# A change to a kernel

A Trainium2 kernel in Tile. Each change is traced through the code before it is run; then its result is given, and at the end why.

## The inputs

From the reference program:

~~~python
D_MODEL = 1024
BATCH = 1
SEQ = 2048
DEPTH = 2
N_EVEN = (DEPTH + 1) // 2
N_ODD = DEPTH // 2
DN_ALPHA = (2.0 * DEPTH) ** 0.25
DN_BETA = (8.0 * DEPTH) ** -0.25
RNN_WIDTH = D_MODEL // 2
RNN_HEADS = 8
RNN_HEAD_DIM = RNN_WIDTH // RNN_HEADS
CONV_WIDTH = 4
RG_C = 8.0
MLA_HEADS = 8
MLA_NOPE = 64
MLA_ROPE = 32
MLA_V = 64
MLA_Q_RANK = D_MODEL // 4
MLA_KV_RANK = D_MODEL // 8
MLA_WIDTH = MLA_HEADS * MLA_V
ROPE_THETA = 10000.0
Q_BLOCK = 128
AB_WIDTH = RNN_WIDTH + MLA_WIDTH
AB_IN = RNN_WIDTH + AB_WIDTH + MLA_Q_RANK + MLA_KV_RANK + MLA_ROPE
SSD_INNER = 2 * D_MODEL
SSD_HEAD_DIM = 64
SSD_HEADS = SSD_INNER // SSD_HEAD_DIM
SSD_GROUPS = 4
SSD_STATE = 128
SSD_CHUNK = 128
SSD_CONV_DIM = SSD_INNER + 2 * SSD_GROUPS * SSD_STATE
SSD_IN = SSD_INNER + SSD_CONV_DIM + SSD_HEADS
kernel_name = "hybrid_rglru_mla_ssd_deepnorm"
~~~

The reference program's inputs, by name, type and shape:

~~~text
x: float32 [1, 2048, 1024]
positions: int32 [1, 2048]
ab_w_in: float32 [1, 1024, 1952]
ab_conv_w: float32 [1, 4, 512]
ab_conv_b: float32 [1, 512]
ab_gate_a_w: float32 [1, 8, 64, 64]
ab_gate_a_b: float32 [1, 512]
ab_gate_x_w: float32 [1, 8, 64, 64]
ab_gate_x_b: float32 [1, 512]
ab_lambda: float32 [1, 512]
mla_q_norm: float32 [1, 256]
mla_kv_norm: float32 [1, 128]
mla_w_uq: float32 [1, 256, 768]
mla_w_ukv: float32 [1, 128, 1024]
ab_w_out: float32 [1, 1024, 1024]
ab_ln_g: float32 [1, 1024]
ab_ln_b: float32 [1, 1024]
ssd_w_in: float32 [1, 1024, 5152]
ssd_conv_w: float32 [1, 4, 3072]
ssd_conv_b: float32 [1, 3072]
ssd_dt_bias: float32 [1, 32]
ssd_a_log: float32 [1, 32]
ssd_d: float32 [1, 32]
ssd_norm: float32 [1, 2048]
ssd_w_out: float32 [1, 2048, 1024]
ssd_ln_g: float32 [1, 1024]
ssd_ln_b: float32 [1, 1024]
~~~

## The kernel

This version passes the check below. Parts that the changes do not touch are left out, as marked.

~~~python
import math
from contextlib import ExitStack
import concourse.bass as bass
import concourse.tile as tile
from concourse import mybir
F32 = mybir.dt.float32
F32R = mybir.dt.float32r
I32 = mybir.dt.int32
AF = mybir.ActivationFunctionType
ALU = mybir.AluOpType
AX = mybir.AxisListType
P = 128
SEQ = 2048
DM = 1024
CH = 512
NCH = SEQ // CH
KB = DM // P
NT = SEQ // P
ALPHA = (2.0 * 2) ** 0.25
NEG = -2.0 ** 100
SCALE = 96 ** -0.5
C_ID, C_TRI, C_ONE = 0, 128, 256
C_FREQ, C_PH, C_TURN = 384, 416, 448
# ... lines 24 to 30 stand in the diff
VB = 2
SP, F1, F2 = 4, 6, 3
VISITS = ([(t, (0,)) for t in range(F1 + F2)] + [(t, (1,)) for t in range(F1 + F2)]
          + [(t, (0, 1)) for t in range(F1 + F2, NT)])
XS = (2, 3, 6, 7, 8, 9, 4, 5, 0, 1)
class K:
    def __init__(self, tc, A, out, dbg=None):
        self.tc, self.nc, self.A, self.out, self.dbg = tc, tc.nc, A, out, dbg or {}
        self.defer = []
        self.unit = 0
    def later(self, lag, fn):
        self.defer.append((self.unit + lag, fn))
    def tick(self):
        self.unit += 1
        while True:
            due = [d for d in self.defer if d[0] <= self.unit]
            if not due:
                return
            d = due[0]
            self.defer.remove(d)
            d[1]()
    def flush(self):
        while self.defer:
            self.tick()
    def flush_of(self, *names):
        while True:
            due = sorted((d for d in self.defer if any(n in d[1].__qualname__ for n in names)), key=lambda d: d[0])
            if not due:
                return
            self.defer.remove(due[0])
            due[0][1]()
    def load_at(self, at, slot, src, lag=3, eng=None, rows=None):
        nc, box = self.nc, []
        eng = eng or (nc.vector, nc.gpsimd)
        def read():
            st = self.stp.tile([P, 1024], F32, tag="st", name="st")
            nc.sync.dma_start(out=st, in_=src)
            box.append(st)
        def split():
            dst = self.W[:, slot] if isinstance(slot, int) else slot
            hi, lo = dst[:, 0:1024], dst[:, 1024:2048]
            if rows is not None:
                for k in range(2):
                    h, w = slice(512 * k, 512 * k + 512), rows[:, k:k + 1]
                    nc.scalar.activation(out=hi[:, h], in_=box[0][:, h], func=AF.Copy, scale=w)
                    nc.vector.scalar_tensor_tensor(out=lo[:, h], in0=box[0][:, h], scalar=w, in1=hi[:, h].bitcast(F32),
                                                   op0=ALU.mult, op1=ALU.subtract)
                return
            if eng[0] is nc.vector:
                nc.scalar.copy(hi, box[0])
            else:
                nc.gpsimd.tensor_scalar(out=hi, in0=box[0], scalar1=1.0, scalar2=0.0, op0=ALU.mult, op1=ALU.add)
            for k in range(2):
                h = slice(512 * k, 512 * k + 512)
                self.lo(eng[k], lo[:, h], box[0][:, h], hi[:, h])
        self.later(at + lag, split)
        if at:
            self.later(at, read)
        else:
            read()
    def psum(self):
        return self.pp.tile([P, 512], F32, tag="ps", name="ps")
    def lo(self, eng, out, src, hi):
        eng.tensor_tensor(out=out, in0=src, in1=hi.bitcast(F32), op=ALU.subtract)
    def mm3(self, ps, terms):
        n = len(terms)
        for i, ((ah, al), (bh, bl)) in enumerate(terms):
            if i and i % 4 == 0:
                self.tick()
            self.nc.tensor.matmul(ps, ah, bh, start=(i == 0), stop=False)
            self.nc.tensor.matmul(ps, ah, bl, start=False, stop=False)
            self.nc.tensor.matmul(ps, al, bh, start=False, stop=(i == n - 1))
    def load_w(self, slot, src):
        nc = self.nc
        st = self.stp.tile([P, 1024], F32, tag="st", name="st")
        nc.sync.dma_start(out=st, in_=src)
        hi, lo = self.W[:, slot, 0:1024], self.W[:, slot, 1024:2048]
        nc.scalar.copy(hi, st)
        self.lo(nc.gpsimd, lo, st, hi)
    def ktile(self, idx):
# ... lines 111 to 113 left out
    def run(self):
        nc, tc, A = self.nc, self.tc, self.A
        with ExitStack() as ctx:
# ... lines 117 to 137 left out
            D["li"] = dp.tile([len(GROUPS), 512], F32, name="d_li")
# ... lines 139 to 181 left out
    def layer0(self):
# ... lines 183 to 205 left out
        with ExitStack() as c2:
            self.at = c2.enter_context(tc.tile_pool(name="at", bufs=1))
            self.prp = lambda: c2.enter_context(tc.tile_pool(name="pr", bufs=2))
# ... lines 209 to 362 left out
    def load_wc(self, s, at=1):
# ... lines 364 to 374 left out
        self.later(at + 2, split)
        self.later(at, read)
# ... lines 377 to 495 left out
    def qkv_begin(self):
# ... lines 497 to 513 left out
        def kunit(pr, c):
            ps = self.psum()
            self.mm3(ps, [((self.wkv[:, 0, pr * 128:pr * 128 + 128], self.wkv[:, 1, pr * 128:pr * 128 + 128]),
                           (cT[c][:, 0, 2], cT[c][:, 1, 2]))])
            def post():
# ... lines 519 to 521 left out
                nc.sync.dma_start(out=self.D["k"][pr, c].bitcast(F32), in_=hl.bitcast(F32))
            self.later(1, post)
        for kb in range(2):
# ... lines 525 to 534 left out
    def phase_qkv(self):
# ... lines 536 to 559 left out
        for n, (pr, c, e) in enumerate(GROUPS):
            if n < 8:
                self.attn_kv(n)
            qunit(2 * pr + e, c)
# ... lines 564 to 571 left out
    def load_k(self, pr, kc, e):
        r = slice(64 * e, 64 * e + 64)
        self.nc.sync.dma_start(out=self.ring[r, 4 * e + kc, :].bitcast(F32),
                               in_=self.D["k"][pr, kc, r].bitcast(F32).rearrange("p s n -> p (s n)"))
# ... lines 576 to 581 left out
    def load_q(self, n):
        pr, c, e = GROUPS[n]
        self.qst[n] = self.stp.tile([P, 512], F32, tag="st", name="st")
        self.nc.sync.dma_start(out=self.qst[n], in_=self.D["q"][2 * pr + e, c])
# ... lines 586 to 589 left out
    def phase_attn(self):
        nc, A, p, v = self.nc, self.A, self.at, self.nc.vector
        vv = self.W[:, 0:8, :].rearrange("p h (k n) -> p h k n", n=128)
        ring, D = self.ring, self.D
        N = len(GROUPS)
        im = self.im
        ptx = p.tile([P, 2, 1024], F32R, name="ptx")
        g, li, y = (p.tile([P, 512], F32, name=k) for k in ("g", "li", "y"))
        half = lambda e: slice(64 * e, 64 * e + 64)
        mx = [p.tile([P, 12], F32, name=f"mx{i}") for i in range(6)]
        sms = [p.tile([P, 8], F32, name=f"ls{i}") for i in range(4)]
        prp = self.prp()
        prob, sums, accs = {}, {}, {}
        ready, flow = [], []
        end = [lambda: None, lambda: None]
        def scores(n, i):
            pr, c, e = GROUPS[n]
            q = ring[:, 8 + n % 2, :]
            qh, ql = q[:, i * 128:i * 128 + 128], q[:, 512 + i * 128:512 + i * 128 + 128]
            m, banks = mx[(4 * n + i) % 6], {}
            nm = m[:, 4:5] if c else m[:, 0:1]
            if i == 0:
                sums[n] = sms[n % 4]
            ls = sums[n]
            def bank(kc):
                nw = 512 if kc < c else 128 * (i + 1)
                ps = self.psum()
                k = ring[:, 4 * e + kc, :]
                nc.tensor.matmul(ps[:, 0:nw], qh, k[:, 0:nw], start=True, stop=False)
                nc.tensor.matmul(ps[:, 0:nw], qh, k[:, 512:512 + nw], start=False, stop=False)
                nc.tensor.matmul(ps[:, 0:nw], ql, k[:, 0:nw], start=False, stop=kc < c)
                if kc == c:
                    nc.tensor.matmul(ps[:, nw - 128:nw], im[:, 0], im[:, 1], start=False, stop=True)
                v.tensor_reduce(out=m[:, kc:kc + 1], in_=ps[:, 0:nw], axis=AX.X, op=ALU.max, negate=True)
                banks[kc] = ps, nw
                if kc == 0:
                    if c:
                        v.tensor_reduce(out=nm, in_=m[:, 0:c + 1], axis=AX.X, op=ALU.min)
                    for b in range(c + 1):
                        self.later(b + EL, lambda b=b: expo(c - b))
            def expo(b):
                if n not in prob:
                    while ready and ready[0][0] < n - 1:
                        trans()
                    prob[n] = prp.tile([P, 7424], F32, tag="pr", name="pr")
                ps, nw = banks[b]
                o = 512 * c * i + 64 * i * (i + 1) + 512 * b
                acc = m[:, 6 + b:7 + b] if c else ls[:, i:i + 1]
                nc.scalar.activation(out=prob[n][:, o:o + nw], in_=ps[:, 0:nw], func=AF.Exp, bias=nm, accum_out=acc)
                if b == 0:
                    if i == 3:
                        ready.extend((n, kb) for kb in range(4 * c + 4))
                    self.later(1, total)
            def total():
                if c:
                    v.tensor_reduce(out=ls[:, i:i + 1], in_=m[:, 6:7 + c], axis=AX.X, op=ALU.add)
                if i == 3:
                    v.reciprocal(out=ls[:, 4:8], in_=ls[:, 0:4])
                    sums.pop(n)
                    self.later(1, lambda: nc.sync.dma_start(out=D["li"][n].rearrange("(i p) -> p i", p=P), in_=ls[:, 4:8]))
            return [lambda kc=kc: bank(kc) for kc in range(c, -1, -1)]
        def trans():
            n, kb = ready.pop(0)
            pr, c, e = GROUPS[n]
            i0 = max(0, kb - 4 * c)
            ps = self.psum()
            for i in range(i0, 4):
                o = 512 * c * i + 64 * i * (i + 1) + kb * 128
                nc.tensor.transpose(ps[:, i * 128:i * 128 + 128], prob[n][:, o:o + 128], self.ident)
            self.cnt += 1
            k = self.cnt % 6
            hl = self.W[:, 8 + k // 2, k % 2 * 1024:k % 2 * 1024 + 1024] if k < 4 else ptx[:, k - 4]
            hl = hl.rearrange("p (s n) -> p s n", s=2)
            w = slice(128 * i0, 512)
            self.later(TL, lambda: nc.scalar.copy(hl[:, 0, w], ps[:, w]))
            self.later(TL + 1, lambda: self.lo(v, hl[:, 1, w], ps[:, w], hl[:, 0, w]))
            flow.append((n, kb, hl, w))
            if kb == 4 * c + 3:
                prob[n] = None
            if len(flow) > LAG:
                pv()
            self.tick()
        def pv():
            n, kb, hl, w = flow.pop(0)
            pr, c, e = GROUPS[n]
# ... lines 675 to 681 stand in the diff
            acc = accs[n]
            for s in range(2):
                nc.tensor.matmul(acc[:, w], vv[:, 2 * pr + e, kb], hl[:, s, w],
                                 start=(kb == 0 and s == 0), stop=(kb == nkb - 1 and s == 1))
            if kb == nkb - 1:
                r, o = half(e), half(1 - e)
                def copy():
                    nc.scalar.copy(y[r], acc[o])
                def gate():
                    nc.gpsimd.tensor_tensor(out=g[r], in0=g[r], in1=li[r], op=ALU.mult)
                def add():
                    v.tensor_tensor(out=y[r], in0=y[r], in1=acc[r], op=ALU.add)
                    accs.pop(n)
                def fin():
                    nc.gpsimd.tensor_tensor(out=y[r], in0=y[r], in1=g[r], op=ALU.mult)
                def store():
                    nc.sync.dma_start(out=D["y0"][4 * c:4 * c + 4, r, 4 + pr, :].rearrange("t p n -> p t n"),
                                      in_=y[r].rearrange("p (t n) -> p t n", n=P))
                self.later(1, copy)
                self.later(2, add)
                left = [gate, fin, store]
                def upto(k):
# ... lines 704 to 710 stand in the diff
            su = [b for i in range(4) for b in scores(n, i)]
            for i, s in enumerate(su):
                s()
                self.tick()
                if i == 1 and n + 1 < N:
                    self.split_q(n + 1)
                if i == 2 and n + 2 < N:
                    self.load_q(n + 2)
                for _ in range(-(-len(ready) // (len(su) - i + SLACK))):
                    trans()
            if pr < 3:
                self.load_k(pr + 1, c, e)
            k = n - (N - 9)
            if 0 <= k < 6:
                self.load_at(0, k, A["wo0"][k], 7, (nc.gpsimd, nc.gpsimd))
        k, old, ws = 0, True, []
        def last_w(i):
            nc.scalar.copy(self.W[:, 6 + i, 0:1024], ws[i])
            self.lo(v, self.W[:, 6 + i, 1024:2048], ws[i], self.W[:, 6 + i, 0:1024])
        def read_w():
            for i in range(2):
                ws.append(self.stp.tile([P, 1024], F32, tag="st", name="st"))
                nc.sync.dma_start(out=ws[i], in_=A["wo0"][6 + i])
        todo = [(0, read_w), (1, lambda: [self.out0_load(tt) for tt in range(4)]),
                (6, lambda: self.out0_split(0)), (8, lambda: self.out0_split(1))]
        while ready or flow or any(d[1].__qualname__.endswith("expo") for d in self.defer):
            while todo and todo[0][0] <= k:
                todo.pop(0)[1]()
            if old and k > 3 and not any(x[0] < N - 1 for x in ready + flow):
                old = False
                self.later(2, lambda: last_w(0))
            k += 1
            if ready:
                trans()
            else:
                if flow:
                    pv()
                self.tick()
        for _, fn in todo:
            fn()
        if old:
            last_w(0)
        last_w(1)
        ps = self.out0_ps = [self.psum(), self.psum()]
        for hf in range(2):
            self.out0_mm(ps[hf], 0, hf, 0, 4)
            self.tick()
        for hf in range(2):
            self.out0_mm(ps[hf], 0, hf, 4, 8)
            self.tick()
    def out0_load(self, tt):
        self.nc.sync.dma_start(out=self.ring[:, 6 + tt % 4, :].bitcast(F32),
                               in_=self.D["y0"][tt].rearrange("p k n -> p (k n)"))
    def out0_split(self, tt):
        nc, r = self.nc, 2 * (tt % 3)
        src = self.ring[:, 6 + tt % 4, :].bitcast(F32)
        nc.scalar.copy(self.ring[:, r, :], src)
        for k, eng in enumerate((nc.vector, nc.gpsimd)):
            h = slice(512 * k, 512 * k + 512)
            self.lo(eng, self.ring[:, r + 1, h], src[:, h], self.ring[:, r, h])
    def out0_mm(self, ps, tt, half, k0, k1):
        r, n0 = 2 * (tt % 3), half * 512
        for kb in range(k0, k1):
            ah, al = (self.ring[:, r + s, kb * 128:kb * 128 + 128] for s in range(2))
            bh, bl = self.W[:, kb, n0:n0 + 512], self.W[:, kb, 1024 + n0:1536 + n0]
            self.nc.tensor.matmul(ps, ah, bh, start=(kb == 0), stop=False)
            self.nc.tensor.matmul(ps, ah, bl, start=False, stop=False)
            self.nc.tensor.matmul(ps, al, bh, start=False, stop=(kb == KB - 1))
    def phase_out0(self, p):
        nc, A, D = self.nc, self.A, self.D
        gb = p.tile([P, 2, DM], F32, name="gb", bufs=1)
        nc.sync.dma_start(out=gb, in_=A["ln0"].partition_broadcast(P))
        xs = {}
        def load_x(tt):
            x = p.tile([P, DM], F32, tag="x", name="x", bufs=4)
            nc.sync.dma_start(out=x, in_=A["x"][tt * P:tt * P + P, :])
            xs[tt] = x, p.tile([P, 20], F32, tag="bn", name="bn", bufs=4)
        def unit(tt, half):
            if tt == 0:
                ps = self.out0_ps[half]
# ... lines 791 to 854 left out
        for kb in range(KB):
# ... lines 856 to 913 left out
    def ssd_weights(self):
        A = self.A
        for s, at in ((6, 1), (7, 1), (8, 4), (9, 5), (0, 7), (1, 8), (2, 10), (3, 11)):
            self.load_at(at, self.wslot(s), A["w1"][0, s])
# ... lines 918 to 920 left out
        for kb in kbs:
            self.nc.sync.dma_start(out=self.xslot(n, kb).bitcast(F32),
                                   in_=self.D["x1T"][n % NCH, :, kb].bitcast(F32).rearrange("p s n -> p (s n)"))
    def phase_ssd(self, ctx):
# ... lines 925 to 1005 left out
        def step(n, j, t0):
# ... lines 1007 to 1082 left out
                    v.tensor_tensor(out=y, in0=y, in1=R["py"], op=ALU.add)
# ... lines 1084 to 1114 left out
            for at, fn in ((-4, prep), (-1, expo), (0, turn), (0, spread), (2, split), (4, products), (4, out), (5, products2), (5, state),
                           (6, norm), (8, scale), (10, back), (10, store), (12, write)):
                self.later(t0 + at, fn)
# ... lines 1118 to 1131 left out
        for n in range(N):
# ... lines 1133 to 1137 left out
            if c == NCH - 1 and g + 1 < 4:
                for s, at in ((4, 1), (5, 2), (6, 6), (7, 10), (8, 14), (0, 16), (1, 19), (2, 21), (3, 24), (9, 26)):
                    self.load_at(at, self.wslot(s), A["w1"][g + 1, s])
# ... lines 1141 to 1160 left out
    def out1_weights(self):
# ... lines 1162 to 1164 left out
        for k, (sl, at) in enumerate(((4, 5), (5, 8), (6, 9), (0, 12), (1, 13), (2, 15), (3, 16), (8, 18), (9, 19), (7, 21))):
            self.o1w[k] = self.W[:, sl]
            self.load_at(at, sl, self.A["wo1"][k], rows=self.nw[:, 2 * (k % 8):2 * (k % 8) + 2])
# ... lines 1168 to 1184 left out
        for kb in range(16):
# ... lines 1186 to 1360 left out
~~~

## The check

Each version is built for the chip and then run in the instruction-level simulator with its race detector on. The run must end, and the outputs must be finite and agree with the reference within bounds. A version can fail by a data race, a semaphore race, a deadlock, NaN or inf, wrong values, a read of memory that it has not written, or a refusal by the build. The simulator fills memory that was never written with NaN and refuses most reads of bytes that still belong to an earlier tile. Tile gives a tile its slot at its first write; tiles of one tag take their slots in the order in which the code first writes them, while other ready work may be reordered; a deadlock over slots is found when the kernel is built.

## Change 1, to the kernel above

~~~diff
--- before.py
+++ after.py
@@ -24,7 +24,7 @@
 NCST = 480
 V_CW, V_CB, V_BA, V_BX, V_LAM, V_QN, V_KN = 0, 16, 20, 24, 28, 32, 34
 NV0 = 35
-GROUPS = [(pr, c, e) for pr in range(4) for c in ((3, 1, 0, 2) if pr == 3 else (3, 2, 1, 0)) for e in range(2)]
+GROUPS = [(pr, c, e) for pr in range(4) for c in ((3, 0, 1, 2) if pr == 3 else (3, 2, 1, 0)) for e in range(2)]
 EL, TL, LAG, SLACK = 3, 1, 5, 4
 GL, GT, RT = 3, 3, 5
 DONE, AT, ST, LA = 3, 1, 2, 2
@@ -675,7 +675,7 @@
             nkb = 4 * c + 4
             if kb == 0:
                 accs[n] = self.psum()
-            if kb == max(0, nkb - 8):
+            if kb == max(3, nkb - 8):
                 end[e]()
                 nc.sync.dma_start(out=li[half(e)], in_=D["li"][n].partition_broadcast(64))
                 nc.sync.dma_start(out=g[half(e)], in_=D["sg"][pr, half(e), c * 512:c * 512 + 512])
@@ -704,7 +704,7 @@
                     while len(left) > k:
                         left.pop(0)()
                 end[e] = lambda: upto(0)
-                for at, k in ((4, 2), (6, 1), (10, 0)):
+                for at, k in ((4, 2), (6, 1), (10, 0)) if c else ((8, 2), (10, 1), (14, 0)):
                     self.later(at, lambda k=k: upto(k))
         for n in range(N):
             pr, c, e = GROUPS[n]
~~~

### Trace

1. Hunks.
- GROUPS: for pr 3 the order of c becomes 3,0,1,2. So n=24,25 are c=3, n=26,27 c=0, n=28,29 c=1 and n=30,31 c=2. It touches `prob`, `mx`, `sms`, the q slots and the W loads through n.
- `max(3, nkb - 8)`: the `li`/`g` loads and `end[e]()` move from kb 0 to kb 3 for c=0 and c=1. For c=2 and c=3 they stay at 4 and 8.
- Deferrals of `left`: for c=0 they become 8, 10, 14 ticks instead of 4, 6, 10.

2. K and q. `load_k(pr + 1, c, e)` runs only for pr<3, so after n=23 all eight pr-3 slices are in ring slots 0..7, and no pr-3 order overwrites one. `split_q(n+1)` writes slot 8+(n+1)%2, last read by the banks of n-1, which are already emitted. This closes.

3. Are `mx` tiles reused too early on the new step c=3 to c=0? Call the unit of the last bank of n=25 U. Its i=3 uses mx (100+3)%6=1. Exps fall at U+3..U+6 and `total` at U+7, reading columns 6..9. Index 1 returns at 4*27+1=109, at least six units later. That bank writes `m[:, 0:1]` only, and the c=3 bias is column 4. Index 0 (n=25, i=2) returns at 108, after its total. `sms[n % 4]` returns four groups later. No overlap.

4. `prob`, two slots. In n=25 the 16 tiles of n=24 become ready at i=4; one trans per unit leaves 4 at the end, with unit U+2. n=26: bank 0 at U+2 is due at U+5; one trans leaves 3; bank 1 at U+4 is due at U+7. At U+5 `expo` for i=0 enters `while ready and ready[0][0] < n - 1: trans()`. Its ticks reach U+7, where `expo` for i=1 is entered with 26 still absent from `prob`. The inner call empties n=24, makes a tile and writes columns 128:384; the outer call then assigns `prob[26]` again and writes 0:128. Does the transpose read unwritten bytes?

5. Slots: n=25 holds one, n=24 has given up the other. The inner tile takes it, loses its last accessor after one ACT write, and the outer tile can only take that same slot. So the bytes hold the right exps, and later ACT writes to the second tile precede the transposes. The same re-entry arises before the edit: n=3 (c=2) has one tile of n=1 left when its first exp is due, and the forced tick meets the next exp. An ownership refusal would already strike there, in a version stated to pass. This is the residual risk, not a new mechanism.

6. Does the re-entry reach `total` early at n=27, so that `ls[:, 0:4]` is inverted before column 0 is written? After step 4 the unit is U+8 with 16 ready. Three trans give U+11; n=26 i=2 ends at U+15 with 10; i=3 has its bank at U+15, ends at U+18 with 8 plus the 4 of n=26. Bank (27,0) at U+18 is due at U+21; two trans leave 6 of n=25. Those six are forced with no other n=27 bank emitted, so there is one tile and no nesting. Then i=1..3 follow in order. At n=26, `expo(26,3)` comes at U+18, after i=0. n=28's first exp finds n=26 drained. This closes.

7. `li`: for n=26 ready comes at U+18, `total` U+19, store U+20. The pv of kb 0 needs five further trans and kb 3 more, so the store precedes the load; Tile orders the DRAM pair.

8. `end[e]()`. n=28 at kb 3 forces whatever of n=26's `left` is still pending. Between lie eight pv calls, at least seven ticks, so `copy` (+1) and `add` (+2) are out before `fin`; the pops keep gate, fin, store in order. For c=0 itself kb 3 is the last block: the previous group is finished and `li` loaded before the new `copy`. n=27 after n=25 is likewise eight calls. Any `upto` call that comes later finds `left` shorter and does nothing.

9. Tail. `out0_load(0..3)` reads the c=0 rows, whose pr-3 stores are now forced by n=28 and 29 if still pending, earlier than before. `load_at` fills W 0..5 after n=23..28, while pr 3 uses `vv` 6 and 7. Staging overlap stays below about three tiles: wo slot 3 splits at U+25, inside the burst.

10. The burst of step 6 holds one score bank, accumulators and a few transpose banks, whose copies are emitted in the nested ticks; none waits for the held score.

11. Forecast: a pass. The riskiest access is the transpose of `prob[26]` after the double assignment; `bufs=2` puts both tiles in one slot. A refusal there would be the failure to expect otherwise.

Verdict before the run: it passes the check (chance of passing: 72 in 100).

### Result

The version passed the check. It also gave the right result on a Trainium2 chip.

## Why change 1 passed

A near version produced NaN or inf:

~~~text
NonfiniteError: d_y0_72 has 8192 nan elements, 6.25%
~~~

From that version to this one:

~~~diff
--- before.py
+++ after.py
@@ -25,5 +25,5 @@
 V_CW, V_CB, V_BA, V_BX, V_LAM, V_QN, V_KN = 0, 16, 20, 24, 28, 32, 34
 NV0 = 35
-GROUPS = [(pr, c, e) for pr in range(4) for c in ((3, 1, 0, 2) if pr == 3 else (3, 2, 1, 0)) for e in range(2)]
+GROUPS = [(pr, c, e) for pr in range(4) for c in ((3, 0, 1, 2) if pr == 3 else (3, 2, 1, 0)) for e in range(2)]
 EL, TL, LAG, SLACK = 3, 1, 5, 4
 GL, GT, RT = 3, 3, 5
~~~

The place most easily broken is the tail's `[self.out0_load(tt) for tt in range(4)]`, due at `k` 1. It reads all rows of the c=0 tiles of `D["y0"]`, so every `store` of c=0 must already be emitted. Tile orders accesses as the code issues them; a later store cannot feed an earlier load.

The near version has this change's delays but keeps c=0 in n=28 and 29. By the printed loops, n=30's twelve tiles become ready at i=3 of n=31, one goes per unit, and with `LAG` 5 the fifth transpose, at i=7, pops n=29's last block. From there to the load: one tick at i=7, two each for i=8 to 11, one at `k` 0, ten in all. The kernel's lag of 10 just fits; 14 does not, and n=31's `end[e]()` at kb 4 comes later still. For n=28, whose last block goes at i=3, the count is 18, enough. The message agrees: 8192 elements are 64 by 128, one half of one pr in one tile of 131072, likely n=29's.

With `(3, 0, 1, 2)`, c=0 is n=26 and 27, and `end[e]()` in n=28 and 29 at kb 3 forces any store left, before the tail. The deciding rule and count come from the code.

The trace in hindsight. Step 9 carries the real reason: the tail reads the c=0 rows, "whose pr-3 stores are now forced by n=28 and 29" if still pending. It did not count the margin under the old order, and so did not see that the longer delays need the new one. Step 11 ranked the transpose of `prob[26]` as riskiest instead. The pass settles step 5's doubt for the checker: the double assignment, whose re-entry recounts correctly for n=26 and also for n=3, is not refused. Step 5's slot argument rests on Tile's allocation, and "about three tiles" in step 9 on a pool size left out. The chip's right result is reported separately from the simulator's pass.

To carry over. When a deferred DRAM store is given a longer lag, count the ticks from its scheduling to the first load of those rows, or find a forced flush before that load; group order decides which stores are pending at the tail.
